# A change to a kernel

A Trainium2 kernel in Tile for eight cores. Each change is traced through the code before it is run; then its result is given, and at the end why.

## The inputs

From the reference program:

~~~python
D_MODEL = 2048
BATCH = 1
SEQ = 512
DEPTH = 1
HEAD_DIM = 64
FOX_HEADS = 8
SWA_HEADS = 8
SWA_KV_HEADS = 2
MOBA_HEADS = 8
FOX_WIDTH = FOX_HEADS * HEAD_DIM
SWA_WIDTH = SWA_HEADS * HEAD_DIM
SWA_KV_WIDTH = SWA_KV_HEADS * HEAD_DIM
MOBA_WIDTH = MOBA_HEADS * HEAD_DIM
Q_BLOCK = 128
SWA_WINDOW = 128
MOBA_BLOCK = 256
MOBA_TOPK = 3
MOBA_Q_CHUNK = 64
DEEPNORM_ALPHA = (2.0 * DEPTH) ** 0.25
DEEPNORM_BETA = (8.0 * DEPTH) ** -0.25
LN_EPS = 1e-5
FORGET_BIAS_INIT = 2.0
NEG_INF = -1e30
IN_SEGMENTS = (
    ("fox_q", FOX_WIDTH), ("fox_k", FOX_WIDTH), ("fox_v", FOX_WIDTH), ("fox_z", FOX_WIDTH), ("fox_f", FOX_HEADS),
    ("swa_q", SWA_WIDTH), ("swa_k", SWA_KV_WIDTH), ("swa_v", SWA_KV_WIDTH), ("swa_z", SWA_WIDTH),
    ("moba_q", MOBA_WIDTH), ("moba_k", MOBA_WIDTH), ("moba_v", MOBA_WIDTH), ("moba_z", MOBA_WIDTH),
    ("gate_fox", D_MODEL), ("gate_swa", D_MODEL), ("gate_moba", D_MODEL),
)
N_IN = sum(size for _, size in IN_SEGMENTS)
def setup_float32(seed: int = 0) -> dict:
    key = jax.random.key(0)
    ks = jax.random.split(key, 11)
    f32 = jnp.float32
    x = jax.random.normal(ks[0], (BATCH, SEQ, D_MODEL), f32)
    col_scale = jnp.concatenate([jnp.full((size,), DEEPNORM_BETA if name.endswith("_v") else 1.0, f32)
                                 for name, size in IN_SEGMENTS])
    forget_offset = jnp.concatenate([jnp.full((size,), FORGET_BIAS_INIT if name == "fox_f" else 0.0, f32)
                                     for name, size in IN_SEGMENTS])
    w_in = jax.random.normal(ks[1], (DEPTH, D_MODEL, N_IN), f32) * (D_MODEL ** -0.5) * col_scale
    b_in = 0.02 * jax.random.normal(ks[2], (DEPTH, N_IN), f32) + forget_offset
    swa_sinks = 0.5 * jax.random.normal(ks[3], (DEPTH, SWA_HEADS), f32)
    w_branch_fox = jax.random.normal(ks[4], (DEPTH, FOX_WIDTH, D_MODEL), f32) * (FOX_WIDTH ** -0.5) * DEEPNORM_BETA
    w_branch_swa = jax.random.normal(ks[5], (DEPTH, SWA_WIDTH, D_MODEL), f32) * (SWA_WIDTH ** -0.5) * DEEPNORM_BETA
    w_branch_moba = jax.random.normal(ks[6], (DEPTH, MOBA_WIDTH, D_MODEL), f32) * (MOBA_WIDTH ** -0.5) * DEEPNORM_BETA
    w_out = jax.random.normal(ks[7], (DEPTH, D_MODEL, D_MODEL), f32) * (D_MODEL ** -0.5) * DEEPNORM_BETA
    ln_gain = 1.0 + 0.02 * jax.random.normal(ks[8], (DEPTH, D_MODEL), f32)
    ln_bias = 0.02 * jax.random.normal(ks[9], (DEPTH, D_MODEL), f32)
    return {"x": x, "w_in": w_in, "b_in": b_in, "swa_sinks": swa_sinks,
            "w_branch_fox": w_branch_fox, "w_branch_swa": w_branch_swa, "w_branch_moba": w_branch_moba,
            "w_out": w_out, "ln_gain": ln_gain, "ln_bias": ln_bias}
def setup_float32(seed=0):
    import zlib
    import numpy as np
    out = dict(_drawn_inputs(seed))
    spreads = {}
    factors = {'b_in': 3.101,
     'swa_sinks': 8.0,
     'w_branch_swa': 3.345,
     'w_branch_moba': 2.983,
     'ln_gain': 8.207,
     'ln_bias': 7.974,
     'w_branch_fox': 5.018}
    for name, (base, spread) in spreads.items():
        noise = np.random.default_rng([zlib.crc32(name.encode()), seed]).standard_normal(out[name].shape)
        drawn = base * np.exp(spread * noise) if base else spread * noise
        out[name] = __import__('jax').numpy.asarray(drawn.astype(out[name].dtype))
    for name, factor in factors.items():
        out[name] = (out[name] * factor).astype(out[name].dtype)
    return out
def setup_inputs():
    return {k: jnp.asarray(v).astype(jnp.bfloat16) for k, v in setup_float32(0).items()}
~~~

## The kernel

This version passes the check below.

~~~python
import numpy as np
import concourse.bass as bass
from concourse import mybir
F32 = mybir.dt.float32
BF = mybir.dt.bfloat16
A = mybir.AluOpType
AF = mybir.ActivationFunctionType
D = 2048
S = 512
NK = 16
ALPHA = 2.0 ** 0.25
EPS = 1e-5
NEG = -1e30
GROUPS = [list(range(8))]
def input_shard_spec():
    return {}
def kernel(tc, ins, outs):
    nc = tc.nc
    x = ins["x"][0]
    w = ins["w_in"][0]
    b_in = ins["b_in"]
    out = outs[0][0]
    wkp = w.rearrange("(k p) n -> p k n", p=128)
    per_core = np.zeros((8, 8), np.float32)
    for c in range(8):
        per_core[c, 0] = 2.0 ** -(c + 1)
        per_core[c, 1] = NEG if c % 4 == 0 else 0.0
        per_core[c, 2:6] = [2.0 ** -(4 * (c // 4) + i + 1) for i in range(4)]
    per_core = nc.inline_tensor(per_core, name="per_core_tab")
    with tc.sbuf_pool(name="sb", bufs=1) as sb, tc.psum_pool(name="ps", bufs=1) as psp:
        BUFS = {"g": 2, "t": 3, "x": 2, "o": 1}
        def ps(tag, shape=(128, 512), dt=F32, name="bank"):
            return psp.tile(list(shape), dt, tag=tag, name=name, bufs=BUFS[tag])
        xs = [sb.tile([128, 4, 512], BF, name=f"xs{c}", tag=f"xs{c}") for c in range(4)]
        xT = sb.tile([128, NK, 128 + S], BF, name="xT")
        W = sb.tile([128, NK, 3, 2, 64], BF, name="W", tag="big16")
        Wvf = sb.tile([128, NK, 129], BF, name="Wvf")
        Wsq = [sb.tile([128, 4, 2, 256], BF, name=f"Wsq{c}", tag=f"wsq{c}") for c in range(4)]
        Wkv = sb.tile([128, NK, 128], BF, name="Wkv")
        Wg = sb.tile([128, NK, 3, 256], BF, name="Wg")
        Wb = sb.tile([128, 8, 256], BF, name="Wb")
        Wbs = sb.tile([128, 4, 256], BF, name="Wbs")
        Wo = sb.tile([128, 2, D], BF, name="Wo")
        xv = x.rearrange("(t p) d -> p t d", p=128)
        def load_x(c, h, eng):
            cs = slice((c * 2 + h) * 256, (c * 2 + h + 1) * 256)
            eng.dma_start(out=xs[c][:, :, h * 256:h * 256 + 256], in_=xv[:, :, cs])
        load_x(0, 0, nc.sync)
        load_x(0, 1, nc.scalar)
        pid = nc.partition_id()
        grp = pid // 4
        blk_n = pid % 4
        ident = sb.tile([128, 128], BF, name="ident")
        nc.gpsimd.memset(ident[:], 0.0)
        nc.gpsimd.affine_select(out=ident[:], in_=ident[:], compare_op=A.not_equal, fill=1.0, base=0,
                                pattern=[[-1, 128]], channel_multiplier=1)
        wfox = w[:, 0:2048].rearrange("(k p) (g h d) -> p k g h d", p=128, g=4, h=8)
        wmob = w[:, 3336:5384].rearrange("(k p) (g h d) -> p k g h d", p=128, g=4, h=8)
        me = bass.ds(pid, 1)
        wgv = w[:, 5384:11528].rearrange("(k p) (g n) -> p k g n", p=128, g=3)
        cs = bass.ds(pid * 256, 256)
        def load_gate(g, n=2):
            for c in range(n):
                ks = slice(c * (NK // n), (c + 1) * (NK // n))
                nc.sync.dma_start(out=Wg[:, ks, g], in_=wgv[:, ks, g, cs])
        for c in range(4):
            ks = slice(c * 4, c * 4 + 4)
            if c:
                load_x(c, 0, nc.sync)
                load_x(c, 1, nc.scalar)
            nc.sync.dma_start(out=Wg[:, ks, 0], in_=wgv[:, ks, 0, cs])
            for i, g in enumerate((0, 1, 3)):
                nc.sync.dma_start(out=W[:, ks, i, 0, :], in_=wfox[:, ks, g, me, :])
                nc.scalar.dma_start(out=W[:, ks, i, 1, :], in_=wmob[:, ks, g, me, :])
        for c in range(2):
            ks = slice(c * 8, c * 8 + 8)
            nc.sync.dma_start(out=Wvf[:, ks, 0:64], in_=wfox[:, ks, 2, me, :])
            nc.scalar.dma_start(out=Wvf[:, ks, 64:128], in_=wmob[:, ks, 2, me, :])
        nc.sync.dma_start(out=Wvf[:, :, 128:129], in_=wkp[:, :, bass.ds(pid + 2048, 1)])
        g8 = sb.tile([8, 2, 256], BF, name="g8")
        for i, n in enumerate(("ln_gain", "ln_bias")):
            nc.gpsimd.dma_start(out=g8[:, i, :], in_=ins[n][0].rearrange("(c f) -> c f", c=8))
        spread = sb.tile([8, 128], BF, name="spread")
        nc.gpsimd.memset(spread[:], 0.0)
        sp3 = spread[:].rearrange("p (r c) -> p r c", c=8)
        nc.gpsimd.affine_select(out=sp3, in_=sp3, compare_op=A.not_equal, fill=1.0, base=0,
                                pattern=[[0, 16], [-1, 8]], channel_multiplier=1)
        bT = sb.tile([128, 3], BF, name="bT")
        bv = sb.tile([128, 129], BF, name="bv")
        bsq = sb.tile([128, 2, 2], BF, name="bsq")
        bkv = sb.tile([128, 2], BF, name="bkv")
        bg = sb.tile([128, 3, 2], BF, name="bg")
        pc = sb.tile([128, 8], F32, name="pc")
        sk = sb.tile([128, 4], BF, name="sk")
        bcol = lambda off, n: b_in[0, bass.ds(off, n)].unsqueeze(1)
        brow = lambda off, n: b_in[0, bass.ds(off, n)].partition_broadcast(128)
        for i, (o0, o1) in enumerate([(0, 3336), (512, 3848), (1536, 4872)]):
            nc.gpsimd.dma_start(out=bT[0:64, i:i + 1], in_=bcol(pid * 64 + o0, 64))
            nc.gpsimd.dma_start(out=bT[64:128, i:i + 1], in_=bcol(pid * 64 + o1, 64))
        nc.gpsimd.dma_start(out=bv[:, 0:64], in_=brow(pid * 64 + 1024, 64))
        nc.gpsimd.dma_start(out=bv[:, 64:128], in_=brow(pid * 64 + 4360, 64))
        nc.gpsimd.dma_start(out=bv[:, 128:129], in_=brow(pid + 2048, 1))
        nc.gpsimd.dma_start(out=pc[:], in_=per_core[me, :].squeeze(0).partition_broadcast(128))
        for i, o in enumerate((2056, 2824)):
            nc.gpsimd.dma_start(out=bsq[:, i, :], in_=b_in[0, bass.ds(grp * 256 + o, 256)].rearrange("(m p) -> p m", p=128))
        nc.gpsimd.dma_start(out=bkv[0:64, 0:1], in_=bcol(grp * 64 + 2568, 64))
        nc.gpsimd.dma_start(out=bkv[64:128, 0:1], in_=bcol(grp * 64 + 2568, 64))
        nc.gpsimd.dma_start(out=bkv[64:128, 1:2], in_=bcol(grp * 64 + 2696, 64))
        nc.gpsimd.dma_start(out=sk[:], in_=ins["swa_sinks"][0, bass.ds(grp * 4, 4)].partition_broadcast(128))
        for g in range(3):
            nc.gpsimd.dma_start(out=bg[:, g, :], in_=b_in[0, bass.ds(pid * 256 + 5384 + g * 2048, 256)].rearrange("(m p) -> p m", p=128))
        for c in range(2):
            ks = slice(c * 8, c * 8 + 8)
            for c2 in (2 * c, 2 * c + 1):
                for i, o in enumerate((2056, 2824)):
                    nc.sync.dma_start(out=Wsq[c2][:, :, i, :], in_=wkp[:, c2 * 4:c2 * 4 + 4, bass.ds(grp * 256 + o, 256)])
            for i, o in enumerate((2568, 2696)):
                nc.sync.dma_start(out=Wkv[:, ks, i * 64:i * 64 + 64], in_=wkp[:, ks, bass.ds(grp * 64 + o, 64)])
        load_gate(2)
        load_gate(1)
        hd = "(h d) c -> d h c"
        nc.sync.dma_start(out=Wb[0:64], in_=ins["w_branch_fox"][0].rearrange(hd, d=64)[:, :, cs])
        nc.sync.dma_start(out=Wb[64:128], in_=ins["w_branch_moba"][0].rearrange(hd, d=64)[:, :, cs])
        nc.sync.dma_start(out=Wbs[:], in_=ins["w_branch_swa"][0].rearrange("(t p) c -> p t c", p=128)[:, :, cs])
        nc.sync.dma_start(out=Wo[:], in_=ins["w_out"][0, cs, :].rearrange("(m p) e -> p m e", p=128))
        xr = sb.tile([128, 4, 256], BF, name="xr")
        nc.sync.dma_start(out=xr[:], in_=x.flatten().rearrange("(b s p f) -> s p b f", b=4, s=8, p=128)[me].squeeze(0))
        gb = [sb.tile([128, 256], F32, name=f"gb{i}") for i in range(2)]
        qf = sb.tile([128, 512], BF, name="qf")
        qm = sb.tile([128, 512], BF, name="qm")
        Vf = sb.tile([128, 4, 128], BF, name="Vf")
        Vm = sb.tile([128, 4, 128], BF, name="Vm")
        sq = sb.tile([128, 4, 128], BF, name="sq")
        Vs = sb.tile([128, 2, 2, 128], BF, name="Vs")
        svT = sb.tile([128, 256], BF, name="svT")
        nc.gpsimd.memset(xT[:, :, 0:128], 0.0)
        nc.gpsimd.memset(qf[64:128], 0.0)
        nc.gpsimd.memset(qm[0:64], 0.0)
        nc.gpsimd.memset(Vf[:, :, 64:128], 0.0)
        nc.gpsimd.memset(Vm[:, :, 0:64], 0.0)
        nc.gpsimd.memset(sq[:], 0.0)
        nc.gpsimd.memset(Vs[:], 0.0)
        nc.gpsimd.memset(svT[0:64], 0.0)
        causneg = sb.tile([128, 128], BF, name="causneg")
        nc.gpsimd.memset(causneg[:], 0.0)
        nc.gpsimd.affine_select(out=causneg[:], in_=causneg[:], compare_op=A.is_ge, fill=NEG, base=0,
                                pattern=[[-1, 128]], channel_multiplier=1)
        tri = sb.tile([128, 512], BF, name="tri")
        nc.gpsimd.memset(tri[:], 8.0)
        nc.gpsimd.affine_select(out=tri[:], in_=tri[:], compare_op=A.is_ge, fill=0.0, base=0,
                                pattern=[[1, 512]], channel_multiplier=-1)
        mb = sb.tile([128, 512], F32, name="mb", tag="mb")
        nc.gpsimd.iota(mb[:], pattern=[[8, 512]], base=-8 * 384, channel_multiplier=-8, allow_small_or_imprecise_dtypes=True)
        sd = sb.tile([128, 256], F32, name="sd")
        nc.gpsimd.iota(sd[:], pattern=[[8, 256]], base=-8 * 128, channel_multiplier=-8, allow_small_or_imprecise_dtypes=True)
        smask = sb.tile([128, 256], F32, name="smask")
        nc.gpsimd.memset(smask[:], 0.0)
        nc.gpsimd.affine_select(out=smask[:], in_=smask[:], compare_op=A.is_ge, fill=NEG, base=128,
                                pattern=[[-1, 256]], channel_multiplier=1)
        nc.gpsimd.affine_select(out=smask[:], in_=smask[:], compare_op=A.is_gt, fill=NEG, base=0,
                                pattern=[[1, 256]], channel_multiplier=-1)
        nc.vector.tensor_scalar(out=mb[:], in0=mb[:], scalar1=pc[:, 0:1], scalar2=None, op0=A.mult)
        nc.gpsimd.affine_select(out=mb[:], in_=mb[:], compare_op=A.is_ge, fill=NEG, base=384,
                                pattern=[[-1, 512]], channel_multiplier=1)
        blk = sb.tile([128, 128], F32, name="blk")
        nc.gpsimd.memset(blk[:], -1.0 / D)
        blk3 = blk[:].rearrange("p (r c) -> p r c", c=8)
        nc.gpsimd.affine_select(out=blk3, in_=blk3, compare_op=A.is_ge, fill=0.0, base=0,
                                pattern=[[-8, 16], [0, 8]], channel_multiplier=1)
        nc.gpsimd.affine_select(out=blk3, in_=blk3, compare_op=A.is_ge, fill=0.0, base=7,
                                pattern=[[8, 16], [0, 8]], channel_multiplier=-1)
        one = sb.tile([128, 1], F32, name="one")
        nc.gpsimd.memset(one[:], 1.0)
        eps = sb.tile([128, 2], F32, name="eps")
        nc.gpsimd.memset(eps[:], EPS)
        ida = sb.tile([128, 2, 128], BF, name="ida")
        nc.gpsimd.tensor_scalar(out=ida[:, 0], in0=ident[:], scalar1=ALPHA, scalar2=None, op0=A.mult)
        nc.vector.scalar_tensor_tensor(out=ida[:, 1], in0=ident[:], scalar=ALPHA, in1=ida[:, 0], op0=A.mult, op1=A.subtract)
        bTf = sb.tile([128, 3], F32, name="bTf")
        bh = sb.tile([128, 9], F32, name="bh")
        tg = sb.tile([128, 3, 2, 512], F32, name="tg")
        T = [ps("t", name=f"T{i}") for i in range(3)]
        def flip(k):
            xp = ps("x", [128, 4, 128], BF, name="xp")
            for t in range(4):
                nc.tensor.transpose(xp[:, t, :], xs[k // 4][:, t, k % 4 * 128:k % 4 * 128 + 128], ident[:])
            nc.vector.tensor_copy(xT[:, k, 128:640], xp[:].rearrange("p t f -> p (t f)"))
        def gate(g, m, k0=0, k1=NK, gp=None):
            gp = ps("g", name="gp") if gp is None else gp
            for k in range(k0, k1):
                nc.tensor.matmul(gp[:], lhsT=Wg[:, k, g, m * 128:(m + 1) * 128], rhs=xT[:, k, 128:640], start=k == 0, stop=k == NK - 1)
            if k1 == NK:
                i = 3 + g * 2 + m
                return nc.scalar.activation(tg[:, g, m], gp[:], AF.Tanh, bias=bh[:, i:i + 1], scale=0.5)
        g0 = [ps("g", name=f"g0{m}") for m in range(2)]
        def gates(k):
            if k < NK:
                for m in range(2):
                    gate(0, m, k, k + 1, g0[m])
        flip(0)
        flip(1)
        gates(0)
        flip(2)
        gates(1)
        for k in range(NK):
            if k == 4:
                gbp = ps("o", [128, 2, 256], name="gbp")
                nc.tensor.matmul(gbp[:], lhsT=spread[:], rhs=g8[:], start=True, stop=True)
                for i in range(2):
                    nc.scalar.copy(gb[i][:], gbp[:, i])
            if k == 11:
                nc.vector.tensor_copy(bTf[:], bT[:])
                nc.vector.tensor_scalar(out=bh[:, 0:1], in0=bT[:, 2:3], scalar1=0.5, scalar2=None, op0=A.mult)
                nc.vector.tensor_scalar(out=bh[:, 1:3], in0=bsq[:, 1, :], scalar1=0.5, scalar2=None, op0=A.mult)
                nc.vector.tensor_scalar(out=bh[:, 3:9], in0=bg[:].rearrange("p a b -> p (a b)"), scalar1=0.5, scalar2=None, op0=A.mult)
            gates(k + 2)
            if k + 3 < NK:
                flip(k + 3)
            for i in range(3):
                nc.tensor.matmul(T[i][:], lhsT=W[:, k, i].rearrange("p a d -> p (a d)"), rhs=xT[:, k, 128:640], start=k == 0, stop=k == NK - 1)
        bsf = sb.tile([128, 6], F32, name="bsf")
        nc.vector.tensor_copy(bsf[:, 0:4], bsq[:].rearrange("p a b -> p (a b)"))
        nc.vector.tensor_copy(bsf[:, 4:5], bkv[:, 0:1])
        nc.vector.tensor_copy(bsf[64:128, 5:6], bkv[64:128, 1:2])
        skf = sb.tile([128, 2, 4], F32, name="skf")
        nc.vector.tensor_copy(skf[:, 0], sk[:])
        nc.vector.tensor_scalar(out=skf[:, 1], in0=sk[:], scalar1=8.0, scalar2=None, op0=A.mult)
        nc.vector.tensor_scalar(out=smask[:, 0:128], in0=smask[:, 0:128], scalar1=pc[:, 1:2], scalar2=None, op0=A.add)
        sbias = sb.tile([128, 4, 256], F32, name="sbias", tag="sbias")
        for i in range(4):
            nc.vector.scalar_tensor_tensor(out=sbias[:, i], in0=sd[:], scalar=pc[:, 2 + i:3 + i], in1=smask[:], op0=A.mult, op1=A.add)
        kT = sb.tile([128, 512], BF, name="kT")
        nc.vector.tensor_scalar(out=qm[64:128], in0=T[0][64:128], scalar1=bTf[64:128, 0:1], scalar2=None, op0=A.add)
        nc.scalar.activation(qf[0:64], T[0][0:64], AF.Identity, bias=bTf[0:64, 0:1])
        nc.vector.tensor_scalar(out=kT[:], in0=T[1][:], scalar1=bTf[:, 1:2], scalar2=None, op0=A.add)
        zt = sb.tile([128, 2, 512], F32, name="zt", tag="zt")
        nc.scalar.activation(zt[:, 0], T[2][:], AF.Tanh, bias=bh[:, 0:1], scale=0.5)
        nc.vector.tensor_scalar(out=zt[:, 1], in0=T[2][:], scalar1=bTf[:, 2:3], scalar2=None, op0=A.add)
        nc.vector.scalar_tensor_tensor(out=zt[:, 0], in0=zt[:, 0], scalar=1.0, in1=zt[:, 1], op0=A.add, op1=A.mult)
        fl = sb.tile([128, 6, 4], F32, name="fl")
        for t in range(4):
            vp = ps("g", [128, 129], name="vp")
            for k in range(NK):
                nc.tensor.matmul(vp[:], lhsT=xT[:, k, 128 + t * 128:256 + t * 128], rhs=Wvf[:, k], start=k == 0, stop=k == NK - 1)
            nc.vector.tensor_tensor(out=Vf[:, t, 0:64], in0=vp[:, 0:64], in1=bv[:, 0:64], op=A.add)
            nc.vector.tensor_tensor(out=Vm[:, t, 64:128], in0=vp[:, 64:128], in1=bv[:, 64:128], op=A.add)
            nc.vector.tensor_tensor(out=fl[:, 0, t:t + 1], in0=vp[:, 128:129], in1=bv[:, 128:129], op=A.add)
        mine = sb.tile([128, 768], BF, name="mine")
        every = sb.tile([128, 8, 768], BF, name="every")
        PTt = sb.tile([128, 2, 4, 512], BF, name="PTf", tag="ptf")
        PTf = {"f": PTt[:, 0], "m": PTt[:, 1]}
        PTs = sb.tile([128, 8, 128], BF, name="PTs")
        xsw = sb.tile([128, NK, 256], BF, name="xsw", tag="xsw")
        def softmax(at, sp, kn, bias, sink=None):
            L = at.tile([128, 512], F32, name="L")
            sm = at.tile([128, 4], F32, name="sm")
            nc.vector.tensor_tensor_reduce(out=L[:, 0:kn], in0=sp, in1=bias, scale=1.0, scalar=-3e38,
                                           op0=A.add, op1=A.max, accum_out=sm[:, 0:1])
            if sink is not None:
                nc.vector.tensor_scalar(out=sm[:, 1:2], in0=sm[:, 0:1], scalar1=sink[1], scalar2=-0.125, op0=A.max, op1=A.mult)
            else:
                nc.vector.tensor_scalar(out=sm[:, 1:2], in0=sm[:, 0:1], scalar1=-0.125, scalar2=None, op0=A.mult)
            P = at.tile([128, 512], BF, name="P")
            nc.scalar.activation(P[:, 0:kn], L[:, 0:kn], AF.Exp, bias=sm[:, 1:2], scale=0.125, accum_out=sm[:, 2:3])
            if sink is not None:
                nc.scalar.activation(sm[:, 3:4], sink[0], AF.Exp, bias=sm[:, 1:2])
                nc.vector.tensor_tensor(out=sm[:, 2:3], in0=sm[:, 2:3], in1=sm[:, 3:4], op=A.add)
            nc.vector.reciprocal(sm[:, 3:4], sm[:, 2:3])
            Pn = at.tile([128, 512], BF, name="Pn")
            nc.vector.tensor_scalar(out=Pn[:, 0:kn], in0=P[:, 0:kn], scalar1=sm[:, 3:4], scalar2=None, op0=A.mult)
            return Pn
        def logits(n, t):
            kn = (t + 1) * 128
            qs = slice(t * 128, kn)
            sp = ps("t", name="sp")
            if n == "f":
                nc.tensor.matmul(sp[:, 0:kn], lhsT=qf[:, qs], rhs=kT[:, 0:kn], start=True, stop=False)
                nc.tensor.matmul(sp[:, kn - 128:kn], lhsT=ident[:], rhs=causneg[:], start=False, stop=True)
            else:
                nc.tensor.matmul(sp[:, 0:kn], lhsT=qm[:, qs], rhs=kT[:, 0:kn], start=True, stop=True)
            return sp
        def attend(at, n, t, sp):
            kn = (t + 1) * 128
            bias = negc[:, 0:kn] if n == "f" else mb[:, 512 - kn:512]
            Pn = softmax(at, sp[:, 0:kn], kn, bias)
            pp = ps("x", [128, 4, 128], BF, name="pp")
            for j in range(t + 1):
                nc.tensor.transpose(pp[:, j], Pn[:, j * 128:kn if j == t else (j + 1) * 128], ident[:])
            nc.vector.tensor_copy(PTf[n][:, 0:t + 1, t * 128:kn], pp[:, 0:t + 1])
        early = [logits("m", t) for t in range(3)]
        negc = sb.tile([128, 512], F32, name="negc", tag="negc")
        with tc.sbuf_pool(name="att", bufs=3) as at:
            for c in range(4):
                nc.gpsimd.tensor_copy(xsw[:, c * 4:c * 4 + 4], xT[:, c * 4:c * 4 + 4, bass.ds(blk_n * 128, 256)])
            sqz = ps("g", [128, 4, 128], name="sqz")
            for i in range(4):
                for k in range(NK):
                    nc.tensor.matmul(sqz[:, i], lhsT=Wsq[k // 4][:, k % 4, i // 2, (i % 2) * 128:(i % 2) * 128 + 128], rhs=xsw[:, k, 128:256], start=k == 0, stop=k == NK - 1)
            skv = ps("g", [128, 256], name="skv")
            for k in range(NK):
                nc.tensor.matmul(skv[:], lhsT=Wkv[:, k], rhs=xsw[:, k], start=k == 0, stop=k == NK - 1)
            zsw = sb.tile([128, 2, 2, 128], F32, name="zsw")
            for j in range(2):
                nc.vector.tensor_scalar(out=sq[0:64, 2 * j], in0=sqz[0:64, j], scalar1=bsf[0:64, j:j + 1], scalar2=None, op0=A.add)
                nc.scalar.activation(sq[64:128, 2 * j + 1], sqz[64:128, j], AF.Identity, bias=bsf[64:128, j:j + 1])
                nc.scalar.activation(zsw[:, 0, j], sqz[:, 2 + j], AF.Tanh, bias=bh[:, 1 + j:2 + j], scale=0.5)
                nc.vector.tensor_scalar(out=zsw[:, 1, j], in0=sqz[:, 2 + j], scalar1=bsf[:, 2 + j:3 + j], scalar2=None, op0=A.add)
            nc.vector.scalar_tensor_tensor(out=zsw[:, 0], in0=zsw[:, 0], scalar=1.0, in1=zsw[:, 1], op0=A.add, op1=A.mult)
            skT = sb.tile([128, 256], BF, name="skT")
            for h in range(2):
                nc.vector.tensor_scalar(out=skT[h * 64:h * 64 + 64], in0=skv[0:64], scalar1=bsf[h * 64:h * 64 + 64, 4:5], scalar2=None, op0=A.add)
            nc.scalar.activation(svT[64:128], skv[64:128], AF.Identity, bias=bsf[64:128, 5:6])
            vsp = ps("x", [128, 2, 128], BF, name="vsp")
            for j in range(2):
                nc.tensor.transpose(vsp[:, j], svT[:, j * 128:(j + 1) * 128], ident[:])
            for a in range(2):
                nc.vector.tensor_copy(Vs[:, a, :, a * 64:a * 64 + 64], vsp[:, :, 64:128])
            nc.scalar.activation(fl[:, 1], fl[:, 0], AF.Abs)
            nc.scalar.activation(fl[:, 1], fl[:, 1], AF.Exp, scale=-1.0)
            nc.scalar.activation(fl[:, 1], fl[:, 1], AF.Ln, bias=1.0)
            nc.vector.scalar_tensor_tensor(out=fl[:, 2], in0=fl[:, 0], scalar=0.0, in1=fl[:, 1], op0=A.min, op1=A.subtract)
            fh = sb.tile([128, 2, 4], BF, name="fh")
            nc.vector.tensor_scalar(out=fh[:, 0], in0=fl[:, 2], scalar1=-1.0, scalar2=None, op0=A.mult)
            nc.vector.scalar_tensor_tensor(out=fh[:, 1], in0=fl[:, 2], scalar=-1.0, in1=fh[:, 0], op0=A.mult, op1=A.subtract)
            fb = sb.tile([128, 2, 4, 128], BF, name="fb")
            for i in range(2):
                nc.vector.tensor_copy(fb[:, i], fh[:, i].unsqueeze(2).to_broadcast([128, 4, 128]))
            ncp = ps("o", name="ncp")
            for t in range(4):
                for i in range(2):
                    nc.tensor.matmul(ncp[:, t * 128:512], lhsT=fb[:, i, t], rhs=tri[:, 0:512 - t * 128], start=t == 0 and i == 0, stop=t == 3 and i == 1)
            nc.scalar.copy(negc[:], ncp[:])
            for t in range(4):
                attend(at, "m", t, early[t] if t < 3 else logits("m", t))
            for t in range(4):
                attend(at, "f", t, logits("f", t))
            ofm = ps("o", name="ofm")
            for t in range(4):
                qs = slice(t * 128, (t + 1) * 128)
                for n, Vn in (("m", Vm), ("f", Vf)):
                    for j in range(t + 1):
                        nc.tensor.matmul(ofm[:, qs], lhsT=Vn[:, j], rhs=PTf[n][:, j, qs], start=n == "m" and j == 0, stop=n == "f" and j == t)
            nc.vector.tensor_tensor(out=mine[:, 0:512], in0=ofm[:], in1=zt[:, 0], op=A.mult)
            ppn = []
            for i in range(4):
                sp = ps("t", [128, 256], name="ssp")
                nc.tensor.matmul(sp[:], lhsT=sq[:, i], rhs=skT[:], start=True, stop=True)
                ppn.append(softmax(at, sp[:], 256, sbias[:, i], (skf[:, 0, i:i + 1], skf[:, 1, i:i + 1])))
                pp = ps("x", [128, 2, 128], BF, name="spp")
                for j in range(2):
                    nc.tensor.transpose(pp[:, j], ppn[i][:, j * 128:(j + 1) * 128], ident[:])
                nc.vector.tensor_copy(PTs[:, 2 * i:2 * i + 2], pp[:])
            osw = ps("o", [128, 2, 128], name="osw")
            for i in range(4):
                a = i % 2
                for j in range(2):
                    nc.tensor.matmul(osw[:, i // 2], lhsT=Vs[:, a, j], rhs=PTs[:, 2 * i + j], start=a == 0 and j == 0, stop=a == 1 and j == 1)
            nc.vector.tensor_tensor(out=mine[:, 512:768].rearrange("p (a b) -> p a b", a=2), in0=osw[:], in1=zsw[:, 0], op=A.mult)
        recv = [sb.tile([128, 8, 256], BF, name=f"recv{b}", tag=f"wsq{b}") for b in range(4)]
        ov = out.flatten().rearrange("(b s p f) -> b p s f", b=4, s=8, p=128)
        final = [sb.tile([128, 8, 256], BF, name=f"final{b}", tag=f"xs{b}") for b in range(4)]
        gate(2, 0)
        gate(2, 1)
        def after(late, early):
            tc.add_manual_dep(late.ins, early.ins.name, mybir.DependencyInfo(mybir.DependencyClass.NoSync, mybir.DependencyReason.DATA), reason="order")
        with tc.collective(replica_groups=GROUPS, shared_outs=[t[:] for t in [every] + recv + final], sems=10) as cc:
            inc = cc.remote_dma_broadcast_einops(every[:], mine[:], remote_sem=cc.sems[0], repeat="R p f -> S p R f")
            cc.wait_inc(cc.sems[0], inc, acquire=[every[:]])
            gate(1, 0)
            last_tanh = gate(1, 1)
            after(nc.scalar.activation(eps[:, 1:2], eps[:, 0:1], AF.Sqrt), last_tanh)
            yT = sb.tile([128, 2, 512], BF, name="yT")
            u = [sb.tile([128, 3, 512], F32, name=f"u{m}", tag=("ptf", "xsw")[m]) for m in range(2)]
            stt = lambda o, t_, p_: nc.vector.scalar_tensor_tensor(out=o, in0=t_, scalar=1.0, in1=p_, op0=A.add, op1=A.mult)
            B = []
            for m in range(2):
                ms = slice(m * 128, (m + 1) * 128)
                bf, bm = ps("t" if m == 0 else "x", name="bf"), ps("t" if m == 0 else "x", name="bm")
                bs = ps("t" if m == 0 else "o", [128, 4, 128], name="bs")
                B.append((bf, bm))
                for h in range(4):
                    gq, j = h // 2, h % 2
                    nc.tensor.matmul(bs[:], lhsT=Wbs[:, h, ms], rhs=every[:, gq * 4:gq * 4 + 4, 512 + j * 128:640 + j * 128], start=h == 0, stop=h == 3)
                for h in range(8):
                    st = dict(start=h == 0, stop=h == 7)
                    nc.tensor.matmul(bf[:], lhsT=Wb[0:64, h, ms], rhs=every[0:64, h, 0:512], **st)
                    nc.tensor.matmul(bm[:], lhsT=Wb[64:128, h, ms], rhs=every[64:128, h, 0:512], **st)
                stt(u[m][:, 2], tg[:, 1, m], bs[:].rearrange("p a b -> p (a b)"))
            def combine(m, q):
                stt(u[m][:, 0, q], tg[:, 0, m, q], B[m][0][:, q])
                stt(u[m][:, 1, q], tg[:, 2, m, q], B[m][1][:, q])
                nc.vector.tensor_tensor(out=u[m][:, 0, q], in0=u[m][:, 0, q], in1=u[m][:, 2, q], op=A.add)
                nc.vector.tensor_tensor(out=yT[:, m, q], in0=u[m][:, 0, q], in1=u[m][:, 1, q], op=A.add)
            combine(0, slice(0, 512))
            rows = [slice(b * 128, (b + 1) * 128) for b in range(4)]
            combine(1, rows[0])
            combine(1, rows[1])
            partt = sb.tile([128, 4, D], BF, name="part", tag="big16")
            last = {}
            def chain(engine, ins):
                if engine in last:
                    after(ins, last[engine])
                last[engine] = ins
            def project(b):
                part = partt[:, b]
                ops = [ps("gtgt"[e], name="op") for e in range(4)]
                for m, e in ([(m, e) for m in range(2) for e in range(4)] if b == 0 else [(m, e) for e in range(4) for m in range(2)]):
                        op = ops[e]
                        mm = nc.tensor.matmul(op[:], lhsT=yT[:, m, b * 128:(b + 1) * 128], rhs=Wo[:, m, e * 512:(e + 1) * 512], start=m == 0, stop=m == 1)
                        if b >= 2:
                            chain("pe", mm)
                for e, op in enumerate(ops):
                    if b == 3 and e == 3:
                        c = e * 512
                        nc.scalar.activation(part[:, c:c + 256], op[:, 0:256], AF.Copy, scale=0.25)
                        nc.vector.tensor_scalar(out=part[:, c + 256:c + 512], in0=op[:, 256:512], scalar1=0.25, scalar2=None, op0=A.mult)
                        continue
                    dst = part[:, e * 512:(e + 1) * 512]
                    if e % 2 or (b < 2 and e == 0):
                        nc.scalar.activation(dst, op[:], AF.Copy, scale=0.25)
                    else:
                        nc.vector.tensor_scalar(out=dst, in0=op[:], scalar1=0.25, scalar2=None, op0=A.mult)
                inc = cc.remote_dma_broadcast_einops(
                    recv[b][:].rearrange_multi_partition("(p c) r f -> p c r f", c=8), part.rearrange("p (c f) -> p c f", c=8),
                    remote_sem=cc.sems[1 + b], rearrange="R (S p) c f -> S p c R f", strict_dest=False)
                cc.wait_inc(cc.sems[1 + b], inc, acquire=[recv[b][:]])
            parts_of = [[slice(0, 128)]] * 3 + [[slice(0, 64), slice(64, 128)]]
            hps, hss, mvs = [], [], []
            def reduce_rows(b):
                hp = ps("xxtx"[b], name="hp")
                hs = sb.tile([128, 2, 256], F32, name=f"hs{b}", tag=("zt", "sbias", "negc", "mb")[b])
                mv = sb.tile([128, 8], F32, name=f"mv{b}")
                for i in range(2):
                    chain("pe", nc.tensor.matmul(hp[:, 0:256], lhsT=ida[:, i], rhs=xr[:, b], start=i == 0, stop=False))
                for r in range(8):
                    chain("pe", nc.tensor.matmul(hp[:, 0:256], lhsT=ident[:], rhs=recv[b][:, r], start=False, stop=r == 7))
                hps.append(hp[:, 0:256])
                hss.append(hs)
                mvs.append((mv, hp[:, 256:257], hp[:, 257:258], hp[:, 256:258]))
            def row_sums(b):
                mv, h = mvs[b][0], hps[b]
                chain("act", nc.scalar.activation(hss[b][:, 1], h, AF.Identity, accum_out=mv[:, 0:1]))
                chain("act", nc.scalar.activation(hss[b][:, 0], h, AF.Square, accum_out=mv[:, 1:2]))
            def row_means(b):
                chain("pe", nc.tensor.matmul(mvs[b][3], lhsT=blk[:], rhs=mvs[b][0][:, 0:2], start=True, stop=True))
            def variance(b):
                mv, nmean, nsq, _ = mvs[b]
                chain("dve", nc.vector.tensor_scalar(out=mv[:, 4:5], in0=nmean, scalar1=nmean, scalar2=nsq, op0=A.mult, op1=A.add))
                chain("dve", nc.vector.tensor_scalar(out=mv[:, 5:6], in0=mv[:, 4:5], scalar1=0.0, scalar2=None, op0=A.min))
                chain("act", nc.scalar.activation(mv[:, 7:8], mv[:, 5:6], AF.Sqrt, bias=eps[:, 0:1], scale=-1.0))
            def centre(b):
                chain("dve", nc.vector.scalar_tensor_tensor(out=hss[b][:, 1], in0=hss[b][:, 1], scalar=mvs[b][1], in1=gb[0][:], op0=A.add, op1=A.mult))
            def rstd(b):
                chain("dve", nc.vector.reciprocal(mvs[b][0][:, 6:7], mvs[b][0][:, 7:8]))
            def scale(b):
                for ps_ in parts_of[b]:
                    chain("dve", nc.vector.scalar_tensor_tensor(out=final[b][ps_, 0], in0=hss[b][ps_, 1], scalar=mvs[b][0][ps_, 6:7], in1=gb[1][ps_], op0=A.mult, op1=A.add))
            project(0)
            combine(1, rows[2])
            project(1)
            combine(1, rows[3])
            project(2)
            reduce_rows(0)
            row_sums(0)
            project(3)
            for step, b in [(row_means, 0), (variance, 0), (reduce_rows, 1), (centre, 0), (rstd, 0), (scale, 0), (row_sums, 1),
                            (reduce_rows, 2), (row_means, 1), (row_sums, 2), (variance, 1), (reduce_rows, 3), (centre, 1), (rstd, 1),
                            (scale, 1), (row_means, 2), (row_sums, 3), (variance, 2), (centre, 2), (rstd, 2), (scale, 2),
                            (row_means, 3), (variance, 3), (centre, 3), (rstd, 3), (scale, 3)]:
                step(b)
            pieces = [(b, ps_) for b in range(4) for ps_ in parts_of[b]]
            for arm in tc.SwitchCoreId([mybir.EngineType.Pool], n=512):
                for n, (b, ps_) in enumerate(pieces if arm.logical % 8 else []):
                    cc.remote_dma_broadcast_einops(final[b][ps_], final[b][ps_, 0], remote_sem=cc.sems[5 + n], repeat="R p f -> S p R f")
            for n, (b, ps_) in enumerate(pieces):
                cc.wait_inc(cc.sems[5 + n], 7 * 2, acquire=[final[b][ps_]])
            with tc.If(pid == 0):
                for b, ps_ in pieces:
                    nc.sync.dma_start(out=ov[b][ps_], in_=final[b][ps_])
~~~

## The check

Each version is built for the chip and then run in the instruction-level simulator with its race detector on. The run must end, and the outputs must be finite and agree with the reference within bounds. A version can fail by a data race, a semaphore race, a deadlock, NaN or inf, wrong values, a read of memory that it has not written, or a refusal by the build. The simulator fills memory that was never written with NaN and refuses most reads of bytes that still belong to an earlier tile. Tile gives a tile its slot at its first write; tiles of one tag take their slots in the order in which the code first writes them, while other ready work may be reordered; a deadlock over slots is found when the kernel is built.

## Change 1, to the kernel above

~~~diff
--- before.py
+++ after.py
@@ -413,7 +413,7 @@
                     if b == 3 and e == 3:
                         c = e * 512
                         nc.scalar.activation(part[:, c:c + 256], op[:, 0:256], AF.Copy, scale=0.25)
-                        nc.vector.tensor_scalar(out=part[:, c + 256:c + 512], in0=op[:, 256:512], scalar1=0.25, scalar2=None, op0=A.mult)
+                        last["dve"] = nc.vector.tensor_scalar(out=part[:, c + 256:c + 512], in0=op[:, 256:512], scalar1=0.25, scalar2=None, op0=A.mult)
                         continue
                     dst = part[:, e * 512:(e + 1) * 512]
                     if e % 2 or (b < 2 and e == 0):
@@ -425,6 +425,7 @@
                     remote_sem=cc.sems[1 + b], rearrange="R (S p) c f -> S p c R f", strict_dest=False)
                 cc.wait_inc(cc.sems[1 + b], inc, acquire=[recv[b][:]])
             parts_of = [[slice(0, 128)]] * 3 + [[slice(0, 64), slice(64, 128)]]
+            fin0 = sb.tile([128, 256], BF, name="fin0")
             hps, hss, mvs = [], [], []
             def reduce_rows(b):
                 hp = ps("xxtx"[b], name="hp")
@@ -454,7 +455,7 @@
                 chain("dve", nc.vector.reciprocal(mvs[b][0][:, 6:7], mvs[b][0][:, 7:8]))
             def scale(b):
                 for ps_ in parts_of[b]:
-                    chain("dve", nc.vector.scalar_tensor_tensor(out=final[b][ps_, 0], in0=hss[b][ps_, 1], scalar=mvs[b][0][ps_, 6:7], in1=gb[1][ps_], op0=A.mult, op1=A.add))
+                    chain("dve", nc.vector.scalar_tensor_tensor(out=final[b][ps_, 0] if b else fin0[:], in0=hss[b][ps_, 1], scalar=mvs[b][0][ps_, 6:7], in1=gb[1][ps_], op0=A.mult, op1=A.add))
             project(0)
             combine(1, rows[2])
             project(1)
@@ -465,15 +466,17 @@
             project(3)
             for step, b in [(row_means, 0), (variance, 0), (reduce_rows, 1), (centre, 0), (rstd, 0), (scale, 0), (row_sums, 1),
                             (reduce_rows, 2), (row_means, 1), (row_sums, 2), (variance, 1), (reduce_rows, 3), (centre, 1), (rstd, 1),
-                            (scale, 1), (row_means, 2), (row_sums, 3), (variance, 2), (centre, 2), (rstd, 2), (scale, 2),
-                            (row_means, 3), (variance, 3), (centre, 3), (rstd, 3), (scale, 3)]:
+                            (scale, 1), (row_means, 2), (row_sums, 3), (variance, 2), (centre, 2), (rstd, 2),
+                            (row_means, 3), (variance, 3), (scale, 2), (centre, 3), (rstd, 3), (scale, 3)]:
                 step(b)
             pieces = [(b, ps_) for b in range(4) for ps_ in parts_of[b]]
+            cc.remote_dma_broadcast_einops(final[0][:], fin0[:], remote_sem=cc.sems[5], repeat="R p f -> S p R f")
             for arm in tc.SwitchCoreId([mybir.EngineType.Pool], n=512):
                 for n, (b, ps_) in enumerate(pieces if arm.logical % 8 else []):
-                    cc.remote_dma_broadcast_einops(final[b][ps_], final[b][ps_, 0], remote_sem=cc.sems[5 + n], repeat="R p f -> S p R f")
+                    if n:
+                        cc.remote_dma_broadcast_einops(final[b][ps_], final[b][ps_, 0], remote_sem=cc.sems[5 + n], repeat="R p f -> S p R f")
             for n, (b, ps_) in enumerate(pieces):
-                cc.wait_inc(cc.sems[5 + n], 7 * 2, acquire=[final[b][ps_]])
+                cc.wait_inc(cc.sems[5 + n], 7 * 2 if n else 16, acquire=[final[b][ps_]])
             with tc.If(pid == 0):
                 for b, ps_ in pieces:
                     nc.sync.dma_start(out=ov[b][ps_], in_=final[b][ps_])
~~~

### Trace

1. The diff, hunk by hunk.
 - Hunk 1: in `project(3)` at e == 3, the returned VectorE `tensor_scalar` is stored in `last["dve"]`. The operands are unchanged.
 - Hunk 2: a new SBUF tile `fin0`, [128, 256] BF, in pool `sb` with a tag of its own.
 - Hunk 3: `scale(0)` writes `fin0[:]` instead of `final[0][:, 0]`.
 - Hunk 4: `(scale, 2)` moves behind `(row_means, 3), (variance, 3)`. Block 0's broadcast leaves the `SwitchCoreId` arm, reads `fin0`, fills `final[0][:]` and raises `cc.sems[5]`. The arm skips n = 0. The wait on `sems[5]` goes from 14 to 16.

2. Hunk 1: is the name defined, and can the edge close a cycle? `last = {}` stands before `def project`, and the result has `.ins`, as every other chained result does. The first `chain("dve", ...)` call is in `variance(0)`, which runs after `project(3)` in the code. So `last["dve"]` is empty until the new line, and nothing is overwritten. The new edge puts variance(0) behind the half-bank evacuation of block 3.
 That evacuation needs project(3)'s last matmul. Its PE chain runs through project(2), `reduce_rows(0)` and project(3), so it needs recv[0], yT rows[3] and op slots. recv[0] comes from the peers' project(0) sends. yT rows[3] comes from the unchained `combine(1, rows[3])`.
 The op slots use "g" (2 buffers) and "t" (3 buffers), freed by the evacuations of projects 1 and 2, none of them chained on "dve". row_sums(0) is on ScalarE and reads only hp0. No path from variance(0) leads back to the evacuation, so the edge is acyclic on each core.
 Across cores, project(3) needs no peer's variance, only `every` and recv[0], which each peer sends before its own project(3). That closes it.

3. Hunk 2: space. `fin0` adds 256 * 2 = 512 bytes per partition, and the total is large, so it is added up.
 - xs/final 16384, xT 20480, big16 (part is larger) 16384, Wvf 4128, wsq 16384, Wkv 4096, Wg 24576: 102432.
 - Wb 4096, Wbs 2048, Wo 8192: 116768.
 - ident 256, g8 1024, spread 256, small biases 480, xr 2048, gb 2048: 122880.
 - qf and qm 2048, Vf and Vm 2048, sq 1024, Vs 1024, svT 512: 129536.
 - causneg 256, tri 1024, mb 2048, sd 1024, smask 1024, blk 512, one and eps 64, ida 512, bTf and bh 96: 136096.
 - tg 12288, bsf and skf 64, sbias 4096, kT 1024, zt 4096, fl 96: 157760.
 - mine 1536, every 12288, ptf 8192, PTs 2048, xsw 8192, negc 2048: 192064.
 - The att pool 3 * 4128 = 12384; zsw 2048, skT 512, fh 32, fb 2048: 209088.
 - yT 2048, mv 128: 211264.
 With fin0 the sum is 211776. The Trainium skill's SBUF page gives about 208 KiB usable, which is 212992. It fits with about 1 KiB left, even with att counted beside everything else.

4. Hunk 3: is the new operand legal and whole? `parts_of[0]` is `[slice(0, 128)]`, so `scale(0)` makes one trip. hss[0][0:128, 1] is [128, 256], gb[1] is [128, 256], and the scalar mv[:, 6:7] is per partition; `fin0[:]` is [128, 256] in SBUF, starting at partition 0 like the inputs. Every byte is written before the broadcast, whose read of `fin0` Tile orders behind `scale(0)`. For b = 3, two trips still write 64 partitions each into final[3].

5. Hunk 4, the reordering: the DVE chain now runs centre(2), rstd(2), variance(3), scale(2), centre(3). Does variance(3) need anything that scale(2) makes? variance(3) reads hp3 columns 256 and 257, from row_means(3), which reads mv3 from row_sums(3). hp3 is tag "x", whose two slots were held by hp0 and hp1; it needs hp0 released. hp0's last reader is centre(0), early in the DVE chain.
 On ScalarE the chain is unchanged: row_sums(3), sqrt(2), sqrt(3). On PE, row_means(3) still follows row_means(2). scale(2) reads hss[2][:, 1], mv2[6] and gb[1], none overwritten by variance(3), whose writes go to mv3. No slot or value depends on the old position.

6. Hunk 4, the broadcast's shape: does it match an existing call? `every[:]` is [128, 8, 768] from `mine[:]` [128, 768] with `repeat="R p f -> S p R f"`. Now `final[0][:]` is [128, 8, 256] from `fin0[:]` [128, 256] with the same string. The slot index R is the sender, so sender c fills `final[0][:, c]` on each receiver.

7. The count on sems[5]. In the version before, seven cores (`arm.logical % 8` nonzero) sent and the wait was `7 * 2`, hence 2 per sender. Now the call stands outside the arms, so all eight cores send: 8 * 2 = 16, and the wait for n = 0 is 16. For n = 1 to 4 the arms still send from cores 1 to 7, and the waits are 14 on sems 6 to 9. The arm's `if n:` leaves no second increment of sems[5]. No other wait uses sems[5]; indices 0 to 9 stay within `sems=10`. The wait equals the total, so no subset of senders can meet it.

8. Can a send overwrite its source or live bytes? Formerly, slot 0 on cores 1 to 7 was the send's source, which was safe because core 0 never sent. For block 0, core 0 now does send into slot 0 everywhere; but the source is `fin0`, which is no destination. No local write to `final[0]` remains. On core 0, slot 0 now comes from its own broadcast, and the loop's wait with `acquire=[final[b][ps_]]` stands before the reads under `tc.If(pid == 0)`.

9. First write of data to `final[0]`: it was scale(0) and is now the remote broadcast. Its slot is xs0's, whose readers are the transposes of `flip(0)` to `flip(3)`. Might a peer write before those end? `final` is listed in `shared_outs`, and recv[b] over the wsq tags likewise gets its data only by a broadcast. The collective's own ready signals must cover the slot. In addition, a peer's fin0 needs recv[0], which needs this core's project(0) data. That data depends on gates, attention and xT, hence on all of this core's flips having read xs0. So the old readers are finished by data dependence.

10. Queue position: the moved send stands ahead of the switch block and needs only `fin0`. project(3)'s sends come earlier in code and do not wait on it. Nothing in the arms produces data that the send or its peers require, so no circular wait forms.

11. Weighing: every suspicion closed by a line. The riskiest new access is core 0's write into slot 0 of each core's `final[0]`; `fin0` as the source and the wait of 16 close it. What stays unseen is how the collective admits a broadcast outside the switch next to ones inside, and the first broadcast on `every` has the same form. The forecast is a pass.

Verdict before the run: it passes the check (chance of passing: 85 in 100).

### Result

The version passed the check.

## Why change 1 passed

A near version failed with a data race:

~~~text
concourse.bass_interp.WorkerRaceCondition: Worker process crashed during simulation: 2 (exit code 1), 3 (exit code 1), 4 (exit code 1), 5 (exit code 1), 6 (exit code 1), 7 (exit code 1), 8 (exit code 1)
Worker 2 raised bass_rust.RaceCondition: Multi-core race on final0_940: prior op issued by core 1, current op issued by core 0 (detected on core 1)
[cut]
~~~

From that version to this one:

~~~diff
--- before.py
+++ after.py
@@ -426,4 +426,5 @@
                 cc.wait_inc(cc.sems[1 + b], inc, acquire=[recv[b][:]])
             parts_of = [[slice(0, 128)]] * 3 + [[slice(0, 64), slice(64, 128)]]
+            fin0 = sb.tile([128, 256], BF, name="fin0")
             hps, hss, mvs = [], [], []
             def reduce_rows(b):
@@ -455,5 +456,5 @@
             def scale(b):
                 for ps_ in parts_of[b]:
-                    chain("dve", nc.vector.scalar_tensor_tensor(out=final[b][ps_, 0], in0=hss[b][ps_, 1], scalar=mvs[b][0][ps_, 6:7], in1=gb[1][ps_], op0=A.mult, op1=A.add))
+                    chain("dve", nc.vector.scalar_tensor_tensor(out=final[b][ps_, 0] if b else fin0[:], in0=hss[b][ps_, 1], scalar=mvs[b][0][ps_, 6:7], in1=gb[1][ps_], op0=A.mult, op1=A.add))
             project(0)
             combine(1, rows[2])
@@ -470,5 +471,5 @@
                 step(b)
             pieces = [(b, ps_) for b in range(4) for ps_ in parts_of[b]]
-            cc.remote_dma_broadcast_einops(final[0][:], final[0][:, 0], remote_sem=cc.sems[5], repeat="R p f -> S p R f")
+            cc.remote_dma_broadcast_einops(final[0][:], fin0[:], remote_sem=cc.sems[5], repeat="R p f -> S p R f")
             for arm in tc.SwitchCoreId([mybir.EngineType.Pool], n=512):
                 for n, (b, ps_) in enumerate(pieces if arm.logical % 8 else []):
~~~

The place most likely to break is slot 0 of `final[0]`. Before this change, cores 1 to 7 wrote their block-0 result there in `scale(0)` and sent from it. That was safe because `if arm.logical % 8` kept core 0 from sending, so no peer's broadcast landed in slot 0.

With the send moved out of the arms, core 0 pushes into slot 0 on every core. The near version still had `final[0][:, 0]` as both the `scale(0)` output and the source. Its run stopped with a "Multi-core race on final0_940", prior op by core 1 and current op by core 0, detected on core 1. The message does not name the pair. By the printed lines core 0 touches core 1's `final[0]` only by its push into slot 0, and core 1 itself touches that slot only in its `scale(0)` write and in the read of its source, so the prior op is one of these two. Nothing makes core 0 wait until core 1 has finished with slot 0.

`fin0` removes both local accesses: `scale(0)` writes it, the broadcast reads it, and no remote write targets it. Each sender then fills only its own slot R, so the eight pushes are disjoint. The rule comes from the code and the message.

The count fits too: eight senders at 2 each give 16, the new wait on `cc.sems[5]`, and `if n:` keeps the arms from adding to it.

The trace in hindsight. Step 8 decided it: core 0 now sends into slot 0 everywhere, and `fin0` is no destination; the near version's message confirms that risk. Step 7's count recounts to 8 * 2 = 16, with 7 * 2 = 14 left for `sems` 6 to 9. Step 3's byte sum recounts to 211776, leaving about 1 KiB of the about 208 KiB.

Step 9 leaned partly on the collective's ready signals, though its data-dependence argument (a peer's `fin0` needs this core's project(0) data) stands on printed lines. Step 11 left open how a broadcast outside the switch sits beside those inside; the pass settles that for the checker. Chip behaviour is not run.

To carry over. When a broadcast is widened to a core that did not send before, check whether that core's destination slot is still written or read locally on the receivers, and recount the semaphore total.
